# Retimed start-up loads, conv-stage weight splits, layer-norm work and tensor-engine filler transposes

A Trainium2 kernel in raw Bass, reviewed for correctness before it was run.

## The reference

~~~python
import jax, jax.numpy as jnp
from jax import lax
import numpy as np
D_MODEL = 1024
BATCH = 1
SEQ = 512
DEPTH = 2
N_MIXERS = 2
CONV_CH = D_MODEL
CONV_KERNEL = 31
GMLP_CHUNK = 128
GMLP_GROUPS = 8
GMLP_DFF = 2 * D_MODEL
GMLP_HALF = GMLP_DFF // 2
GMLP_GROUP_CH = GMLP_HALF // GMLP_GROUPS
FFN_HIDDEN = 2816
FFN_CONV = 3
DEEPNORM_ALPHA = (2.0 * DEPTH) ** 0.25
DEEPNORM_BETA = (8.0 * DEPTH) ** -0.25
LN_EPS = 1e-5
N_CONV_LAYERS = (DEPTH + 1) // 2
N_GMLP_LAYERS = DEPTH // 2
kernel_name = "hybrid_conformer_gmlp_deepnorm"
def layer_norm(x, g, b):
    xf = x.astype(jnp.float32)
    mu = jnp.mean(xf, axis=-1, keepdims=True)
    xc = xf - mu
    var = jnp.mean(xc * xc, axis=-1, keepdims=True)
    y = xc * lax.rsqrt(var + LN_EPS)
    return (y * g.astype(jnp.float32) + b.astype(jnp.float32)).astype(x.dtype)
def causal_depthwise_conv(x, w, b):
    k, c = w.shape
    y = lax.conv_general_dilated(
        x, w[:, None, :].astype(x.dtype), window_strides=(1,), padding=[(k - 1, 0)],
        dimension_numbers=("NWC", "WIO", "NWC"), feature_group_count=c)
    return y + b
def conformer_conv_module(x, w_in, b_in, w_dw, b_dw, ln_g, ln_b, w_out, b_out):
    h = x @ w_in + b_in
    a, gate = jnp.split(h, 2, axis=-1)
    h = a * jax.nn.sigmoid(gate)
    h = causal_depthwise_conv(h, w_dw, b_dw)
    h = jax.nn.silu(layer_norm(h, ln_g, ln_b))
    return h @ w_out + b_out
def chunked_spatial_gating(x, w_in, b_in, ln_g, ln_b, w_s, b_s, w_out, b_out):
    bsz, t, _ = x.shape
    z = jax.nn.gelu(x @ w_in + b_in, approximate=False)
    u, v = jnp.split(z, 2, axis=-1)
    v = layer_norm(v, ln_g, ln_b)
    n_chunks = t // GMLP_CHUNK
    v = v.reshape(bsz, n_chunks, GMLP_CHUNK, GMLP_GROUPS, GMLP_GROUP_CH)
    mask = jnp.tril(jnp.ones((GMLP_CHUNK, GMLP_CHUNK), dtype=bool))
    w_causal = jnp.where(mask[None], w_s, jnp.zeros((), w_s.dtype))
    s = jnp.einsum("gts,bnsgc->bntgc", w_causal, v) + b_s.T[:, :, None]
    s = s.reshape(bsz, t, GMLP_HALF)
    return (u * s) @ w_out + b_out
def conv_ffn(x, w_up, b_up, w_dw, b_dw, w_down, b_down):
    h = x @ w_up + b_up
    h = causal_depthwise_conv(h, w_dw, b_dw)
    g, val = jnp.split(h, 2, axis=-1)
    return (jax.nn.silu(g) * val) @ w_down + b_down
def setup_inputs(seed: int = 0) -> dict:
    key = jax.random.key(seed)
    ks = iter(jax.random.split(key, 32))
    def nrm(shape, std):
        return jax.random.normal(next(ks), shape, jnp.float32) * std
    def xavier_out(shape):
        fan_in, fan_out = shape[-2], shape[-1]
        return nrm(shape, DEEPNORM_BETA * (2.0 / (fan_in + fan_out)) ** 0.5)
    na, nb, d = N_CONV_LAYERS, N_GMLP_LAYERS, D_MODEL
    inp = {}
    inp["x"] = nrm((BATCH, SEQ, d), 1.0)
    inp["conv_w_in"] = nrm((na, d, 2 * CONV_CH), d ** -0.5)
    inp["conv_b_in"] = nrm((na, 2 * CONV_CH), 0.02)
    inp["conv_w_dw"] = nrm((na, CONV_KERNEL, CONV_CH), CONV_KERNEL ** -0.5)
    inp["conv_b_dw"] = nrm((na, CONV_CH), 0.02)
    inp["conv_ln_g"] = 1.0 + nrm((na, CONV_CH), 0.05)
    inp["conv_ln_b"] = nrm((na, CONV_CH), 0.02)
    inp["conv_w_out"] = xavier_out((na, CONV_CH, d))
    inp["conv_b_out"] = nrm((na, d), 0.02)
    inp["gmlp_w_in"] = nrm((nb, d, GMLP_DFF), d ** -0.5)
    inp["gmlp_b_in"] = nrm((nb, GMLP_DFF), 0.02)
    inp["gmlp_ln_g"] = 1.0 + nrm((nb, GMLP_HALF), 0.05)
    inp["gmlp_ln_b"] = nrm((nb, GMLP_HALF), 0.02)
    inp["gmlp_w_s"] = nrm((nb, GMLP_GROUPS, GMLP_CHUNK, GMLP_CHUNK), 0.5 * GMLP_CHUNK ** -0.5)
    inp["gmlp_b_s"] = 1.0 + nrm((nb, GMLP_GROUPS, GMLP_CHUNK), 0.1)
    inp["gmlp_w_out"] = xavier_out((nb, GMLP_HALF, d))
    inp["gmlp_b_out"] = nrm((nb, d), 0.02)
    inp["ffn_w_up"] = nrm((DEPTH, d, 2 * FFN_HIDDEN), d ** -0.5)
    inp["ffn_b_up"] = nrm((DEPTH, 2 * FFN_HIDDEN), 0.02)
    inp["ffn_w_dw"] = nrm((DEPTH, FFN_CONV, 2 * FFN_HIDDEN), FFN_CONV ** -0.5)
    inp["ffn_b_dw"] = nrm((DEPTH, 2 * FFN_HIDDEN), 0.02)
    inp["ffn_w_down"] = xavier_out((DEPTH, FFN_HIDDEN, d))
    inp["ffn_b_down"] = nrm((DEPTH, d), 0.02)
    inp["norm1_g"] = 1.0 + nrm((DEPTH, d), 0.05)
    inp["norm1_b"] = nrm((DEPTH, d), 0.02)
    inp["norm2_g"] = 1.0 + nrm((DEPTH, d), 0.05)
    inp["norm2_b"] = nrm((DEPTH, d), 0.02)
    return inp
def reference(x, conv_w_in, conv_b_in, conv_w_dw, conv_b_dw, conv_ln_g, conv_ln_b,
              conv_w_out, conv_b_out, gmlp_w_in, gmlp_b_in, gmlp_ln_g, gmlp_ln_b,
              gmlp_w_s, gmlp_b_s, gmlp_w_out, gmlp_b_out, ffn_w_up, ffn_b_up,
              ffn_w_dw, ffn_b_dw, ffn_w_down, ffn_b_down, norm1_g, norm1_b,
              norm2_g, norm2_b):
    for i in range(DEPTH):
        j = i // N_MIXERS
        if i % N_MIXERS == 0:
            y = conformer_conv_module(x, conv_w_in[j], conv_b_in[j], conv_w_dw[j], conv_b_dw[j],
                                      conv_ln_g[j], conv_ln_b[j], conv_w_out[j], conv_b_out[j])
        else:
            y = chunked_spatial_gating(x, gmlp_w_in[j], gmlp_b_in[j], gmlp_ln_g[j], gmlp_ln_b[j],
                                       gmlp_w_s[j], gmlp_b_s[j], gmlp_w_out[j], gmlp_b_out[j])
        x = layer_norm(DEEPNORM_ALPHA * x + y, norm1_g[i], norm1_b[i])
        y = conv_ffn(x, ffn_w_up[i], ffn_b_up[i], ffn_w_dw[i], ffn_b_dw[i],
                     ffn_w_down[i], ffn_b_down[i])
        x = layer_norm(DEEPNORM_ALPHA * x + y, norm2_g[i], norm2_b[i])
    return x
_drawn_inputs = setup_inputs
def setup_inputs(seed=0):
    import zlib
    import numpy as np
    out = dict(_drawn_inputs(seed))
    spreads = {}
    factors = {'conv_b_in': 8.0,
     'conv_b_dw': 6.127,
     'conv_ln_g': 4.127,
     'conv_ln_b': 8.0,
     'conv_b_out': 4.019,
     'gmlp_b_in': 8.0,
     'gmlp_ln_g': 8.0,
     'gmlp_ln_b': 42.643,
     'gmlp_b_out': 4.05,
     'ffn_b_up': 5.427,
     'ffn_b_dw': 5.555,
     'ffn_b_down': 2.798,
     'gmlp_b_s': 2.877}
    for name, (base, spread) in spreads.items():
        noise = np.random.default_rng([zlib.crc32(name.encode()), seed]).standard_normal(out[name].shape)
        drawn = base * np.exp(spread * noise) if base else spread * noise
        out[name] = __import__('jax').numpy.asarray(drawn.astype(out[name].dtype))
    for name, factor in factors.items():
        out[name] = (out[name] * factor).astype(out[name].dtype)
    return out
~~~

## The kernel before

This version passed the check below.

Parts that the change does not touch are left out, as marked.

~~~python
import concourse.bass as bass
from concourse import mybir
P = 128
D = 1024
SEQ = 512
DEPTH = 2
NT = SEQ // P
KD = D // P
HID = 2816
KH = HID // P
HALF = 512
TAPS = 31
PAD = TAPS - 1
FTAPS = 3
FPAD = FTAPS - 1
GROUPS = 8
ALPHA = (2.0 * DEPTH) ** 0.25
EPS = 1e-5
UNIT = 1024
U_CONV_IN = 0
U_CONV_OUT = U_CONV_IN + 2 * KD
U_UP0 = U_CONV_OUT + KD
U_DOWN0 = U_UP0 + 2 * KH
U_GV = U_DOWN0 + KH
U_GU = U_GV + KD
U_GOUT = U_GU + KD
U_UP1 = U_GOUT + KD
U_DOWN1 = U_UP1 + 2 * KH
UNITS = U_DOWN1 + KH
RAW = 4
RING = 4
LEAD = 3
WARM = 20
LAST = 4
EARLY = (U_UP0, U_GV, U_UP1)
IS_EARLY = [any(e <= u < e + RING for e in EARLY) for u in range(UNITS)]
IN_RING = [u for u in range(UNITS) if not IS_EARLY[u]]
PE_TAPS = [11] * (KD - 1) + [17]
DV_TAPS = [TAPS - n for n in PE_TAPS]
C_CIN_B = 0
C_CDW_W = C_CIN_B + 2 * KD
C_CDW_B = C_CDW_W + KD * TAPS
C_CLN_G = C_CDW_B + KD
C_CLN_B = C_CLN_G + KD
C_GU_B = C_CLN_B + KD
C_FUP_B = C_GU_B + KD
C_FDW_W = C_FUP_B + DEPTH * KH * 2
C_FDW_B = C_FDW_W + DEPTH * KH * 2 * FTAPS
NPAR = C_FDW_B + DEPTH * KH * 2
(R_N1G, R_N1B, R_N2G, R_N2B, R_N3G, R_N3B, R_N4G, R_N4B, R_BO1, R_BO2, R_BO3, R_BO4,
 R_GVB, R_GLG, R_GLB, R_GBS, NROW) = range(17)
def build_trunk(nc, x_tm_d, x_fm_d, weights_d, params_d, rows_d, spatial_d, out_d):
    f32 = mybir.dt.float32
    f32r = mybir.dt.float32r
    ALU = mybir.AluOpType
    ACT = mybir.ActivationFunctionType
    base = (nc.sbuf_base + 63) // 64 * 64
    at = [base]
    def place(name, shape, dt, offset=None):
# ... lines 60 to 65 left out
        return nc.alloc_sbuf_tensor_at(name, shape, dt, offset=offset)
    raw = place("raw", [P, RAW, UNIT], f32)
    wh = place("wh", [P, RING, UNIT], f32r)
    wl = place("wl", [P, RING, UNIT], f32r)
    xh = place("xh", [P, KD, SEQ], f32r)
    xl = place("xl", [P, KD, SEQ], f32r)
    res = place("res", [P, NT, D], f32)
    par = place("par", [P, NPAR], f32)
    brow = place("brow", [P, D], f32)
    ident = place("ident", [P, P], f32)
    half_m = place("half_m", [P, NT], f32)
    spare = place("spare", [P, NT], f32)
# ... lines 78 to 100 left out
    CW = PAD + SEQ
# ... lines 102 to 112 left out
    diagl = [place(f"diagl{b}", [P, PE_TAPS[KD - 2 + b], P], f32r) for b in range(2)]
    ctm = place("ctm", [P, NT, D], f32)
    slb = place("slb", [P, 2, SEQ], f32)
    assert at[0] <= hend
# ... lines 117 to 130 left out
    ps = nc.alloc_psum_tensor("ps", [P, 8, 512], f32)
# ... lines 132 to 142 left out
    w_hi = sem("w_hi")
    w_lo = sem("w_lo")
    w_used = sem("w_used")
    x_hi = sem("x_hi")
    x_lo = sem("x_lo")
    res0_ok = sem("res0_ok")
    res_ok = sem("res_ok")
# ... lines 150 to 178 left out
    PAD_TAPS = 2 * 2 * FTAPS
# ... lines 180 to 199 left out
    XC = X0 + KD
    XN = [XC + 2 * NT * (n + 1) for n in range(3)]
# ... lines 202 to 208 left out
        return wh[:, q, :], wl[:, q, :]
    def wait_split(eng, u):
        if u == U_UP0:
            eng.wait_ge(w_used, U_CONV_OUT + 4)
        elif u == U_GV:
            eng.wait_ge(w_used, U_GV - LAST)
        elif u == U_UP1:
            eng.wait_ge(sp, GROUPS)
        elif not IS_EARLY[u] and IN_RING.index(u) >= RING:
            eng.wait_ge(w_used, IN_RING[IN_RING.index(u) - RING] + 1)
    block = nc.Block()
    block.__enter__()
    @block.sync
    def _(eng):
        def load(slot, unit):
            eng.dma_start(raw[:, slot, :], weights_d[bass.ds(unit, 1), :, :].rearrange("o p n -> p (o n)")
                          ).then_inc(raw_in[slot], 16)
        load(0, 0)
        for k in range(KD):
            eng.dma_start(xraw[:, k, :], x_fm_d[:, k, :]).then_inc(xfm_in[k], 16)
        load(1, 1)
        eng.dma_start(par[:, :], params_d).then_inc(par_in, 16)
        load(2, 2)
        load(3, 3)
        eng.wait_ge(x_lo, KD)
        eng.dma_start(brow[:, :], rows_d[R_BO1:R_BO1 + 1, :].partition_broadcast(P)).then_inc(bo_in, 16)
        for t in range(NT):
            eng.dma_start(res[:, t, :], x_tm_d[t * P:(t + 1) * P, :]).then_inc(xtm_in, 16)
        eng.dma_start(grow[:, :], rows_d[R_N1G:R_N1G + 1, :].partition_broadcast(P)).then_inc(norm_in, 16)
        eng.dma_start(brow_n[:, :], rows_d[R_N1B:R_N1B + 1, :].partition_broadcast(P)).then_inc(norm_in, 16)
        with eng.Fori(1, UNITS // RAW) as i:
            for s in range(RAW):
                eng.wait_ge(w_lo, i * RAW + (s - RAW + 1))
                load(s, i * RAW + s)
        for t in range(NT):
            eng.wait_ge(x_ok, 3 * NT + t + 1)
            eng.dma_start(out_d[t * P:(t + 1) * P, :], res[:, t, :]).then_inc(out_done, 16)
        eng.wait_ge(out_done, 16 * NT)
    @block.gpsimd
    def _(eng):
        def root(k, t, n):
            eng.wait_ge(eps_ok, k + 1)
            eng.tensor_tensor(rstd[:, t:t + n], veps[:, t:t + n], half_m[:, t:t + n], ALU.pow).then_inc(rstd_ok, 1)
        def mixer_root(k, seen, t, n):
            eng.wait_ge(var_ok, seen)
            eng.tensor_scalar(veps[:, t:t + n], mv[:, t:t + n, 1], EPS, None, ALU.add).then_inc(eps_ok, 1)
            root(k, t, n)
        def norm_root(k, seen, t):
            eng.wait_ge(sq_ok, seen)
            eng.tensor_scalar(veps[:, t:t + 1], sqs[:, t:t + 1], 1.0 / D, EPS, ALU.mult, ALU.add).then_inc(eps_ok, 1)
            root(k, t, 1)
        eng.memset(half_m[:, :], -0.5).then_inc(const_ok, 1)
        eng.memset(ident[:, :], 0.0).then_inc(const_ok, 1)
        eng.wait_ge(const_ok, 2)
        eng.affine_select(out=ident[:, :], in_=ident[:, :], compare_op=ALU.not_equal, fill=1.0, base=0,
                          pattern=[[-1, P]], channel_multiplier=1).then_inc(const_ok, 1)
        eng.wait_ge(xtm_in, 16 * NT)
        eng.wait_ge(bo_in, 16)
        for t in range(NT):
            eng.tensor_scalar(res[:, t, :], res[:, t, :], ALPHA, None, ALU.mult).then_inc(res_mul, 1)
            eng.wait_ge(res_mul, t + 1)
            eng.tensor_tensor(res[:, t, :], res[:, t, :], brow[:, :], ALU.add).then_inc(res0_ok, 1)
        mixer_root(0, 1, 0, NT)
        for n in range(2):
# ... lines 273 to 279 left out
        for n in range(2, 4):
            for t in range(NT):
                norm_root(1 + (n + 1) * NT + t, n * NT + t + 1, t)
    @block.scalar
    def _(eng):
        def his(units):
            for u in units:
                if u < UNITS:
                    wait_split(eng, u)
                    eng.wait_ge(raw_in[u % RAW], 16 + u // RAW * 16)
                    eng.activation(split_at(u)[0], raw[:, u % RAW, :], ACT.Copy).then_inc(w_hi, 1)
        def row(dst, r, s):
            eng.dma_start(dst, rows_d[r:r + 1, :].partition_broadcast(P)).then_inc(s, 16)
        def table_of(func):
            eng.activation(spare[:, :], half_m[:, :], func)
        eng.wait_ge(const_ok, 1)
        def norm_rows(n):
            row(grow[:, :], R_N1G + 2 * n, norm_in)
            row(brow_n[:, :], R_N1B + 2 * n, norm_in)
        table_of(ACT.Sigmoid)
        his([0])
        for k in range(KD):
            eng.wait_ge(xfm_in[k], 16)
            eng.activation(xh[:, k, :], xraw[:, k, :], ACT.Copy).then_inc(x_hi, 1)
        his(range(1, LEAD))
        eng.wait_ge(par_in, 16)
        eng.wait_ge(const_ok, 3)
        def diagonals(j):
            if j == 0:
                eng.wait_ge(dw_ok, 2)
            if j >= 2:
                eng.wait_ge(dw_pe, j - 1)
            for q in range(PE_TAPS[j]):
                c = j * TAPS + DV_TAPS[j] + q
                eng.activation(diagh[j % 2][:, q, :], ident[:, :], ACT.Copy, scale=par[:, C_CDW_W + c:C_CDW_W + c + 1])
                last = eng.activation(diagl[j % 2][:, q, :], ident[:, :], ACT.Copy, scale=dwl[:, c:c + 1])
            last.then_inc(diag, 1)
        def ct_out(j):
            eng.wait_ge(ct_pe, j + 1)
            eng.activation(ctm[:, :, j * P:(j + 1) * P],
                           ps[:, 6 + j % 2, :].rearrange("p (t n) -> p t n", t=NT), ACT.Copy).then_inc(ct_ok, 1)
        diagonals(0)
        for j in range(KD):
            his([2 * j + LEAD])
            eng.wait_ge(w_used, 2 * j + 1)
            if j >= 1:
                eng.wait_ge(glu_s, j)
            b = C_CIN_B + KD + j
            eng.activation(sig[:, :], ps[:, 2 * j % 4, :], ACT.Sigmoid, bias=par[:, b:b + 1]).then_inc(gate_s, 1)
            his([2 * j + 1 + LEAD])
            eng.wait_ge(glu_s, j + 1)
            if j >= 2:
                eng.wait_ge(dw_pe, j - 1)
            eng.activation(gluh[:, j % 2, PAD:CW], glu[:, j % 2, PAD:CW], ACT.Copy).then_inc(glu_hi, 1)
            if j >= 2:
                ct_out(j - 2)
            if j + 1 < KD:
                diagonals(j + 1)
        eng.wait_ge(res0_ok, NT)
        row(brow[:, :], R_BO2, bo_in)
        ct_out(KD - 2)
        table_of(ACT.Silu)
        eng.wait_ge(ct_stat, 1)
        ct_out(KD - 1)
        ahead = {0: U_CONV_OUT + 3, 3: U_CONV_OUT + 4, 5: U_CONV_OUT + 5, 7: U_CONV_OUT + 6}
        for k in range(KD):
            eng.wait_ge(zt, k + 1)
            if k >= 2:
                eng.wait_ge(x_lo, X0 + k - 1)
            eng.activation(slb[:, k % 2, :], ps[:, 4 + k % 2, :], ACT.Silu, scale=par[:, C_CLN_G + k:C_CLN_G + k + 1],
                           bias=par[:, C_CLN_B + k:C_CLN_B + k + 1]).then_inc(sl, 1)
            eng.wait_ge(sl, k + 1)
            eng.activation(xh[:, k, :], slb[:, k % 2, :], ACT.Copy).then_inc(x_hi, 1)
            if k in ahead:
                his([ahead[k]])
        his([U_CONV_OUT + 7])
        his(range(U_UP0, U_UP0 + RING))
        def squared(n, t):
            eng.wait_ge(mean_ok, n * NT + t + 1)
            eng.activation(squares[:, :], res[:, t, :], ACT.Square, bias=negm[:, t:t + 1],
                           accum_out=sqs[:, t:t + 1]).then_inc(sq_ok, 1)
        def block_hi(n, t):
            for q in range(2):
                eng.wait_ge(xt, 2 * (n * NT + t) + q + 1)
                eng.activation(xh[:, 4 * q:4 * q + 4, t * P:(t + 1) * P],
                               ps[:, B0[n] + 2 * (t % 2) + q, :].rearrange("p (k n) -> p k n", k=4), ACT.Copy).then_inc(x_hi, 1)
        def norm(n):
            for t in range(NT - 1):
# ... lines 368 to 374 left out
        def ffn_up(layer, u0, bank0):
            first_tap = PAD_TAPS * (layer + 1) + 6 * KH * layer
            slot0 = IN_RING.index(u0 + RING) % RING
            def tile(i, q, ahead):
                pair = i * 2 + q
                done = first_tap + 6 * q
                ahead(2 * q)
                for v, (buf, signal) in enumerate(((gpad, g_in), (vpad, v_in))):
                    eng.wait_ge(w_used, i * 4 + (u0 + 2 * q + v + 1))
                    eng.wait_ge(tap, i * 12 + (done - 3 + 3 * v))
                    c = pair * 2 + (C_FUP_B + 2 * KH * layer + v)
                    eng.activation(buf[:, FPAD:], ps[:, bank0 + 2 * q + v, :], ACT.Identity,
                                   bias=par[:, bass.ds(c, 1)]).then_inc(signal, 1)
                    if v == 0:
                        ahead(2 * q + 1)
                eng.wait_ge(tap, i * 12 + (done + 3))
                eng.activation(gacc[:, :], gacc[:, :], ACT.Silu).then_inc(gs, 1)
                eng.wait_ge(pr, pair + (layer * KH + 1))
                eng.activation(hh[:, bass.ds(pair, 1), :].rearrange("p o n -> p (o n)"), prod[:, :], ACT.Copy).then_inc(h_hi, 1)
            for q in range(2):
                tile(0, q, lambda c: his([u0 + c + LEAD] if c else []))
            with eng.Fori(1, KH // 2) as i:
                def ahead(c):
                    slot, part = (slot0 + c + LEAD) % RING, (u0 + c + LEAD) % RAW
                    eng.wait_ge(w_used, i * 4 + (u0 + c + LEAD - RING + 1))
                    eng.wait_ge(raw_in[part], i * 16 + 16 * ((u0 + c + LEAD) // RAW + 1))
                    eng.activation(wh[:, slot, :], raw[:, part, :], ACT.Copy).then_inc(w_hi, 1)
                for q in range(2):
# ... lines 403 to 408 left out
        norm_rows(1)
        his(range(U_DOWN0 + LEAD, U_GV + RING))
        norm(1)
        eng.wait_ge(w_used, U_GV)
# ... lines 413 to 419 left out
        for h in range(2):
            for t in range(NT):
                eng.wait_ge(v_ev, h * NT + t + 1)
                eng.activation(vtm[:, t, h * HALF:(h + 1) * HALF], vtm[:, t, h * HALF:(h + 1) * HALF], ACT.Gelu).then_inc(v_gelu, 1)
                if h == 0:
                    his([U_GV + 4 + t])
            if h == 0:
                his(range(U_GU, U_GU + LEAD))
        his([U_GU + LEAD])
        eng.wait_ge(ws_m, 1)
        eng.activation(wsh[:, :, :], wsraw[:, :, :], ACT.Copy).then_inc(ws_hi, 1)
        for j in range(KD):
            eng.wait_ge(w_used, U_GU + j + 1)
            eng.activation(uu[:, j, :], ps[:, 4 + j % 4, :], ACT.Gelu, bias=par[:, C_GU_B + j:C_GU_B + j + 1]).then_inc(u_gelu, 1)
            his([U_GU + 4 + j])
            if j < NT:
                eng.wait_ge(v_n, j + 1)
# ... lines 437 to 439 left out
        for g in range(GROUPS):
# ... lines 441 to 444 left out
            if g % 2 and g >= 3:
                his([U_GOUT + 4 + (g - 3) // 2])
        his([U_GOUT + 7])
        his(range(U_UP1, U_UP1 + RING))
        norm(2)
        ffn_up(1, U_UP1, 0)
        eng.wait_ge(h_lo, 2 * KH)
        norm_rows(3)
        his(range(U_DOWN1 + LEAD, UNITS))
        norm(3)
    @block.vector
    def _(eng):
        def los(units):
            for u in units:
                if u < UNITS:
                    wait_split(eng, u)
                    eng.wait_ge(w_hi, u + 1)
                    h, l = split_at(u)
                    eng.tensor_tensor(l, raw[:, u % RAW, :], h.bitcast(f32), ALU.subtract).then_inc(w_lo, 1)
        seq = [0]
        def stat(ins):
            seq[0] += 1
            ins.then_inc(st_ok, 1)
            return seq[0]
        eng.memset(glu[:, :, 0:PAD], 0.0).then_inc(dw_ok, 1)
        eng.memset(gluh[:, :, 0:PAD].bitcast(f32), 0.0)
        eng.memset(glul[:, :, 0:PAD].bitcast(f32), 0.0)
        los([0])
        for k in range(KD):
            eng.wait_ge(x_hi, k + 1)
            eng.tensor_tensor(xl[:, k, :], xraw[:, k, :], xh[:, k, :].bitcast(f32), ALU.subtract).then_inc(x_lo, 1)
        los([1])
        eng.wait_ge(par_in, 16)
        n = stat(eng.tensor_copy(dwh[:, :], par[:, C_CDW_W:C_CDW_W + KD * TAPS]))
        eng.wait_ge(st_ok, n)
        eng.tensor_tensor(dwl[:, :], par[:, C_CDW_W:C_CDW_W + KD * TAPS], dwh[:, :].bitcast(f32), ALU.subtract).then_inc(dw_ok, 1)
        los([2])
        taps_before = 0
        for j in range(KD):
            los([2 * j + LEAD])
            eng.wait_ge(gate_s, j + 1)
            eng.wait_ge(w_used, 2 * j + 2)
            eng.scalar_tensor_tensor(out=glu[:, j % 2, PAD:CW], in0=ps[:, (2 * j + 1) % 4, :], scalar=par[:, C_CIN_B + j:C_CIN_B + j + 1],
                                     in1=sig[:, :], op0=ALU.add, op1=ALU.mult).then_inc(glu_s, 1)
            los([2 * j + 1 + LEAD])
            eng.wait_ge(glu_hi, j + 1)
            eng.tensor_tensor(glul[:, j % 2, PAD:CW], glu[:, j % 2, PAD:CW], gluh[:, j % 2, PAD:CW].bitcast(f32),
                              ALU.subtract).then_inc(glu_lo, 1)
            for k in range(DV_TAPS[j]):
                c = C_CDW_W + j * TAPS + k
                if k == 0:
                    eng.tensor_scalar(acc[:, 0, :], glu[:, j % 2, 0:SEQ], par[:, c:c + 1],
                                      par[:, C_CDW_B + j:C_CDW_B + j + 1], ALU.mult, ALU.add).then_inc(dw_tap, 1)
                elif k == 1:
                    eng.tensor_scalar(acc[:, 1, :], glu[:, j % 2, 1:1 + SEQ], par[:, c:c + 1], None, ALU.mult).then_inc(dw_tap, 1)
                else:
                    eng.wait_ge(dw_tap, taps_before + k - 1)
                    eng.scalar_tensor_tensor(out=acc[:, k % 2, :], in0=glu[:, j % 2, k:k + SEQ], scalar=par[:, c:c + 1],
                                             in1=acc[:, k % 2, :], op0=ALU.mult, op1=ALU.add).then_inc(dw_tap, 1)
            taps_before += DV_TAPS[j]
            if j in (5, 6):
                eng.wait_ge(ct_ok, 4)
                for t in (2 * j - 10, 2 * j - 9):
                    stat(eng.bn_stats(stats[:, t, 0, :], ctm[:, t, 0:HALF]))
            if j == KD - 1:
                eng.wait_ge(ct_ok, KD - 1)
                for t in range(NT):
                    stat(eng.bn_stats(stats[:, t, 1, :], ctm[:, t, HALF:D - P]))
            eng.wait_ge(dw_tap, taps_before)
            n = stat(eng.tensor_tensor(acc[:, 0, :], acc[:, 0, :], acc[:, 1, :], ALU.add))
            eng.wait_ge(st_ok, n)
            eng.wait_ge(dw_pe, j + 1)
            if j >= 2:
                eng.wait_ge(ct_pe, j - 1)
            eng.tensor_tensor(cbuf[:, j % 2, :], acc[:, 0, :], ps[:, 4 + j % 2, :], ALU.add).then_inc(conv_c, 1)
        eng.wait_ge(ct_pe, KD)
        for t in range(NT):
            ins = eng.bn_stats(stats[:, t, 2, :], ps[:, 6 + (KD - 1) % 2, t * P:(t + 1) * P])
        ins.then_inc(ct_stat, 1)
        eng.wait_ge(ct_stat, 1)
        for t in range(NT):
            ins = eng.bn_aggr(mv[:, t, :], stats[:, t, :, :].rearrange("p a b -> p (a b)"))
        ins.then_inc(var_ok, 1)
        eng.wait_ge(var_ok, 1)
        eng.wait_ge(rstd_ok, 1)
        eng.wait_ge(ct_ok, KD)
        for h in range(4):
            for t in range(NT):
                c = ctm[:, t, 2 * h * P:2 * (h + 1) * P]
                eng.tensor_scalar(c, c, mv[:, t, 0:1], rstd[:, t:t + 1], ALU.subtract, ALU.mult).then_inc(zc, 1)
        ahead = {0: U_CONV_OUT + 3, 3: U_CONV_OUT + 4, 5: U_CONV_OUT + 5, 7: U_CONV_OUT + 6}
        for k in range(KD):
            eng.wait_ge(x_hi, X0 + k + 1)
            eng.tensor_tensor(xl[:, k, :], slb[:, k % 2, :], xh[:, k, :].bitcast(f32), ALU.subtract).then_inc(x_lo, 1)
            if k in ahead:
                los([ahead[k]])
        los([U_CONV_OUT + 7])
        def half_sum(n, t, h):
            r = res[:, t, h * HALF:(h + 1) * HALF]
            bank = (B1 if h else B0)[n] + t
            return stat(eng.scalar_tensor_tensor(out=r, in0=ps[:, bank, :], scalar=1.0, in1=r, op0=ALU.mult, op1=ALU.add,
                                                 accum_out=sums[:, t, h:h + 1]))
        def first_halves(n, u_half):
            eng.wait_ge(w_used, u_half)
            if n == 0:
                eng.wait_ge(res0_ok, NT)
            for t in range(NT):
                half_sum(n, t, 0)
        def second_half(n, t, u_end):
            if t < NT - 1:
                eng.wait_ge(blk, blk_of[n] + t + 1)
            else:
                eng.wait_ge(w_used, u_end)
            eng.wait_ge(st_ok, half_sum(n, t, 1))
            eng.tensor_scalar(negm[:, t:t + 1], sums[:, t, 0:1], sums[:, t, 1:2], -1.0 / D, ALU.add, ALU.mult).then_inc(mean_ok, 1)
            if t == 0:
                eng.wait_ge(norm_in, 32 * (n + 1))
            eng.wait_ge(mean_ok, n * NT + t + 1)
            eng.scalar_tensor_tensor(out=scaled[:, :], in0=res[:, t, :], scalar=negm[:, t:t + 1], in1=grow[:, :],
                                     op0=ALU.add, op1=ALU.mult).then_inc(nrm, 1)
            eng.wait_ge(nrm, n * NT + t + 1)
            eng.wait_ge(rstd_ok, 1 + n * NT + t + 1 + (NT if n >= 2 else 0))
            eng.scalar_tensor_tensor(out=res[:, t, :], in0=scaled[:, :], scalar=rstd[:, t:t + 1], in1=brow_n[:, :],
                                     op0=ALU.mult, op1=ALU.add).then_inc(x_ok, 1)
        def block_lo(n, t):
            for q in range(2):
                eng.wait_ge(x_hi, XC + n * 2 * NT + 2 * t + q + 1)
                eng.tensor_tensor(xl[:, 4 * q:4 * q + 4, t * P:(t + 1) * P],
                                  ps[:, B0[n] + 2 * (t % 2) + q, :].rearrange("p (k n) -> p k n", k=4),
                                  xh[:, 4 * q:4 * q + 4, t * P:(t + 1) * P].bitcast(f32), ALU.subtract).then_inc(x_lo, 1)
        def norm(n, u_end):
            for t in range(NT - 1):
# ... lines 577 to 583 left out
        def residual(n):
            eng.wait_ge(bo_in, 16 * (n + 1))
            for t in range(NT):
                eng.scalar_tensor_tensor(out=res[:, t, :], in0=res[:, t, :], scalar=ALPHA, in1=brow[:, :],
                                         op0=ALU.mult, op1=ALU.add).then_inc(res_ok, 1)
        def ffn_up(layer, u0):
# ... lines 590 to 595 left out
            def tile(i, q, ahead):
                pair = i * 2 + q
                done = first_tap + 6 * q
                ahead(2 * q)
                for v, (buf, sums_v, signal) in enumerate(((gpad, gacc, g_in), (vpad, vacc, v_in))):
                    eng.wait_ge(signal, pair + (layer * KH + 1))
                    cb = pair * 2 + (C_FDW_B + 2 * KH * layer + v)
                    for k in range(FTAPS):
                        cw = pair * (2 * FTAPS) + (C_FDW_W + FTAPS * (2 * KH * layer + v) + FTAPS - 1 - k)
                        off = FPAD - k
                        if k == 0:
                            eng.tensor_scalar(sums_v[:, :], buf[:, off:off + SEQ], par[:, bass.ds(cw, 1)], par[:, bass.ds(cb, 1)],
                                              ALU.mult, ALU.add).then_inc(tap, 1)
                        else:
                            eng.wait_ge(tap, i * 12 + (done + 3 * v + k))
                            eng.scalar_tensor_tensor(out=sums_v[:, :], in0=buf[:, off:off + SEQ], scalar=par[:, bass.ds(cw, 1)],
                                                     in1=sums_v[:, :], op0=ALU.mult, op1=ALU.add).then_inc(tap, 1)
                eng.wait_ge(tap, i * 12 + (done + 6))
                eng.wait_ge(gs, pair + (layer * KH + 1))
                eng.tensor_tensor(prod[:, :], gacc[:, :], vacc[:, :], ALU.mult).then_inc(pr, 1)
                ahead(2 * q + 1)
                eng.wait_ge(h_hi, pair + (layer * KH + 1))
                eng.tensor_tensor(hl[:, bass.ds(pair, 1), :].rearrange("p o n -> p (o n)"), prod[:, :],
                                  hh[:, bass.ds(pair, 1), :].rearrange("p o n -> p (o n)").bitcast(f32), ALU.subtract).then_inc(h_lo, 1)
            for q in range(2):
                tile(0, q, lambda c: los([u0 + c + LEAD] if c else []))
            residual(2 * layer + 1)
            with eng.Fori(1, KH // 2) as i:
                def ahead(c):
                    slot, part = (slot0 + c + LEAD) % RING, (u0 + c + LEAD) % RAW
                    eng.wait_ge(w_hi, i * 4 + (u0 + c + LEAD + 1))
                    eng.tensor_tensor(wl[:, slot, :], raw[:, part, :], wh[:, slot, :].bitcast(f32), ALU.subtract).then_inc(w_lo, 1)
                for q in range(2):
                    tile(i, q, ahead)
        def ffn_down(n, u0):
            los(range(u0 + LEAD, u0 + KH // 2 + RING))
            first_halves(n, u0 + KH // 2)
            los(range(u0 + KH // 2 + RING, u0 + KH + (RING if n < 3 else 0)))
            norm(n, u0 + KH)
        first_halves(0, U_CONV_OUT + 4)
# ... lines 636 to 640 left out
        for h in range(2):
            for t in range(NT):
# ... lines 643 to 646 left out
                cols = slice(h * HALF, (h + 1) * HALF)
                eng.tensor_tensor(vtm[:, t, cols], ps[:, 4 - 4 * h + t, :], gvrow[:, cols], ALU.add).then_inc(v_ev, 1)
                if h == 0:
                    los([U_GV + 4 + t])
# ... lines 651 to 678 left out
        def gated(g):
            eng.wait_ge(sp, g + 1)
            bias = bsrow[:, g:g + 1, :].broadcast_to([P, NT, P])
            s_g = ps[:, g % 4, :].rearrange("p (n t) -> p n t", n=NT)
            eng.tensor_tensor(s_g, s_g, bias, ALU.add).then_inc(sp_b, 1)
            eng.wait_ge(sp_b, g + 1)
            eng.wait_ge(u_gelu, g + 1)
            eng.tensor_tensor(uu[:, g, :], ps[:, g % 4, :], uu[:, g, :], ALU.mult).then_inc(us_s, 1)
        los(range(U_GU + 8, U_GU + 10))
        gated(0)
        gated(1)
        los(range(U_GU + 10, U_GU + 12))
        for g in range(GROUPS):
            if g >= 2:
# ... lines 693 to 695 left out
            if g % 2 and g >= 3:
                los([U_GOUT + 4 + (g - 3) // 2])
        los([U_GOUT + 7])
        first_halves(2, U_GOUT + 4)
        los(range(U_UP1, U_UP1 + RING))
        norm(2, U_UP1)
        ffn_up(1, U_UP1)
        ffn_down(3, U_DOWN1)
    @block.tensor
    def _(eng):
        def up(w, bank, cols=slice(0, SEQ), before=None):
            w_h, w_l = w
            for k in range(KD):
                if before is not None:
                    before(k)
                a, b = w_h[:, k * P:(k + 1) * P], w_l[:, k * P:(k + 1) * P]
                eng.matmul(ps[:, bank, cols], a, xh[:, k, cols], start=(k == 0), stop=False)
                eng.matmul(ps[:, bank, cols], a, xl[:, k, cols], start=False, stop=False)
                mm = eng.matmul(ps[:, bank, cols], b, xh[:, k, cols], start=False, stop=(k == KD - 1))
            return mm
        def down(u, c, t, bank, st_h, st_l, k, first, last):
            h, l = split_at(u)
            w_h, w_l = h[:, c * HALF:(c + 1) * HALF], l[:, c * HALF:(c + 1) * HALF]
            s_h, s_l = st_h[:, k, t * P:(t + 1) * P], st_l[:, k, t * P:(t + 1) * P]
            eng.matmul(ps[:, bank + t, :], s_h, w_h, start=first, stop=False)
            eng.matmul(ps[:, bank + t, :], s_h, w_l, start=False, stop=False)
            return eng.matmul(ps[:, bank + t, :], s_l, w_h, start=False, stop=last)
        def down_by_k(u0, n, bank, st_h, st_l, k0, kn, before=None):
            for i in range(n):
                eng.wait_ge(w_lo, u0 + i + 1)
                for c in range(2):
                    k = k0 + 2 * i + c
                    if before is not None:
                        before(k)
                    for t in range(NT):
                        mm = down(u0 + i, c, t, bank, st_h, st_l, k, k == 0, k == kn - 1)
                mm.then_inc(w_used, 1)
        def down_by_block(u0, n, bank, st_h, st_l, k0, kn, after, before=None):
            for t in range(NT):
                if before is not None:
                    before(t)
                for i in range(n):
                    if t == 0:
                        eng.wait_ge(w_lo, u0 + i + 1)
                    for c in range(2):
                        k = k0 + 2 * i + c
                        mm = down(u0 + i, c, t, bank, st_h, st_l, k, k == 0, k == kn - 1)
                    if t == NT - 1:
                        mm.then_inc(w_used, 1)
# ... lines 745 to 747 left out
        def unit_conv(u):
            j = u // 2
            eng.wait_ge(w_lo, u + 1)
            if j >= 2:
                eng.wait_ge(glu_s if u % 2 else gate_s, j - 1)
            def before(k):
                if u == 0:
                    eng.wait_ge(x_lo, k + 1)
            up(split_at(u), u % 4, before=before).then_inc(w_used, 1)
        def taps(j):
            eng.wait_ge(glu_lo, j + 1)
            eng.wait_ge(diag, j + 1)
            if j >= 2:
                eng.wait_ge(conv_c, j - 1)
            b, n = j % 2, PE_TAPS[j]
            for q in range(n):
                k = DV_TAPS[j] + q
                eng.matmul(ps[:, 4 + b, :], diagh[b][:, q, :], gluh[:, b, k:k + SEQ], start=(q == 0), stop=False)
                eng.matmul(ps[:, 4 + b, :], diagh[b][:, q, :], glul[:, b, k:k + SEQ], start=False, stop=False)
                mm = eng.matmul(ps[:, 4 + b, :], diagl[b][:, q, :], gluh[:, b, k:k + SEQ], start=False, stop=(q == n - 1))
            mm.then_inc(dw_pe, 1)
        def to_tm(j):
            eng.wait_ge(conv_c, j + 1)
            if j >= 2:
                eng.wait_ge(ct_ok, j - 1)
            for t in range(NT):
                mm = eng.transpose(ps[:, 6 + j % 2, t * P:(t + 1) * P], cbuf[:, j % 2, t * P:(t + 1) * P], ident[:, :])
            mm.then_inc(ct_pe, 1)
        eng.wait_ge(const_ok, 3)
        for _ in range(WARM):
            eng.transpose(ps[:, 7, 0:P], ident[:, :], ident[:, :])
        for j in range(KD + 2):
            if j < KD:
                unit_conv(2 * j)
            if j >= 2:
                to_tm(j - 2)
            if 1 <= j <= KD:
                taps(j - 1)
            if j < KD:
                unit_conv(2 * j + 1)
        def to_fm(k):
            if k % 2 == 0:
                eng.wait_ge(zc, NT * (k // 2 + 1))
            if k >= 2:
                eng.wait_ge(sl, k - 1)
            for t in range(NT):
                mm = eng.transpose(ps[:, 4 + k % 2, t * P:(t + 1) * P], ctm[:, t, k * P:(k + 1) * P], ident[:, :])
            mm.then_inc(zt, 1)
        def conv_tile(k):
            if k == 0:
                to_fm(0)
                to_fm(1)
            elif k + 1 < KD:
                to_fm(k + 1)
            eng.wait_ge(x_lo, X0 + k + 1)
        def block_fm(n, t):
            eng.wait_ge(x_ok, n * NT + t + 1)
            for q in range(2):
                if t >= 2:
                    eng.wait_ge(x_lo, XC + n * 2 * NT + 2 * (t - 2) + q + 1)
                elif t == 0 and q == 0:
                    eng.wait_ge(mean_ok, n * NT + 1)
                for k in range(4):
                    mm = eng.transpose(ps[:, B0[n] + 2 * (t % 2) + q, k * P:(k + 1) * P],
                                       res[:, t, (4 * q + k) * P:(4 * q + k + 1) * P], ident[:, :])
                mm.then_inc(xt, 1)
        def after(n):
            def f(t):
                if t == 2 and n < 3:
                    block_fm(n, 0)
                    block_fm(n, 1)
                if t == 3 and n < 3:
                    block_fm(n, 2)
            return f
        def wait_x(n, t):
            eng.wait_ge(x_lo, XC + n * 2 * NT + 2 * (t + 1))
        down_by_k(U_CONV_OUT, 4, 0, xh, xl, 0, KD, conv_tile)
        down_by_block(U_CONV_OUT + 4, 4, 4, xh, xl, 0, KD, after(0))
        def ffn(layer, n, u_up, u_down):
            wait_x(n - 1, 2)
            early = (NT - 1) * P
            for c in range(2):
                eng.wait_ge(w_lo, u_up + c + 1)
                up(split_at(u_up + c), B1[n - 1] + c, slice(0, early))
            block_fm(n - 1, 3)
            wait_x(n - 1, 3)
            for c in range(4):
                eng.wait_ge(w_lo, u_up + c + 1)
                up(split_at(u_up + c), B1[n - 1] + c, slice(early if c < 2 else 0, SEQ)).then_inc(w_used, 1)
            slot0 = IN_RING.index(u_up + RING) % RING
            with eng.Fori(1, KH // 2) as i:
                for c in range(4):
                    eng.wait_ge(w_lo, i * 4 + (u_up + c + 1))
                    eng.wait_ge(tap, i * 12 + (PAD_TAPS * layer + 6 * KH * layer + 3 * c + 1))
                    slot = (slot0 + c) % RING
# ... lines 843 to 854 left out
        def spatial(g):
# ... lines 856 to 860 left out
            for n in range(NT):
                o = ps[:, g % 4, n * P:(n + 1) * P]
                a, b = vh[:, n, g * P:(g + 1) * P], vl[:, n, g * P:(g + 1) * P]
                eng.matmul(o, a, wsh[:, g, :], start=True, stop=False)
# ... lines 865 to 867 left out
        for j in range(KD):
            eng.wait_ge(w_lo, U_GU + j + 1)
            if j < 4:
                eng.wait_ge(v_ev, j + 1)
            else:
                eng.wait_ge(u_gelu, j - 3)
            up(split_at(U_GU + j), 4 + j % 4).then_inc(w_used, 1)
# ... lines 875 to 887 left out
def kernel(**inputs):
    import numpy as np
    import concourse.bacc as bacc
    from concourse.bass_utils import run_bass_kernel_spmd
    a = {k: np.asarray(v) for k, v in inputs.items()}
# ... lines 893 to 931 left out
    args = [nc.dram_tensor(k, v.shape, mybir.dt.from_np(v.dtype), kind="ExternalInput").ap() for k, v in arrays.items()]
    out = nc.dram_tensor("d_out", (SEQ, D), mybir.dt.float32, kind="ExternalOutput").ap()
# ... lines 934 to 937 left out
~~~

## The change

The change removes idle time in the Conformer convolution stage. Weight units 4 to 7 are loaded as soon as their raw slots are free, with the residual tiles interleaved between them, and the loop of loads then starts at trip 2. Scalar and vector work that is not yet needed (first diagonals, some weight splits, the last pair of normalised channel blocks) moves off the critical path. Dummy transposes fill the tensor engine's gaps so that its clock stays up.

~~~diff
--- before.py
+++ after.py
@@ -29,9 +29,8 @@
 UNITS = U_DOWN1 + KH
 RAW = 4
 RING = 4
 LEAD = 3
-WARM = 20
 LAST = 4
 EARLY = (U_UP0, U_GV, U_UP1)
 IS_EARLY = [any(e <= u < e + RING for e in EARLY) for u in range(UNITS)]
 IN_RING = [u for u in range(UNITS) if not IS_EARLY[u]]
@@ -229,15 +228,17 @@
         load(1, 1)
         eng.dma_start(par[:, :], params_d).then_inc(par_in, 16)
         load(2, 2)
         load(3, 3)
-        eng.wait_ge(x_lo, KD)
+        for u in range(RAW, 2 * RAW):
+            eng.wait_ge(w_lo, u - RAW + 1)
+            load(u - RAW, u)
+            t = u - RAW
+            eng.dma_start(res[:, t, :], x_tm_d[t * P:(t + 1) * P, :]).then_inc(xtm_in, 16)
         eng.dma_start(brow[:, :], rows_d[R_BO1:R_BO1 + 1, :].partition_broadcast(P)).then_inc(bo_in, 16)
-        for t in range(NT):
-            eng.dma_start(res[:, t, :], x_tm_d[t * P:(t + 1) * P, :]).then_inc(xtm_in, 16)
         eng.dma_start(grow[:, :], rows_d[R_N1G:R_N1G + 1, :].partition_broadcast(P)).then_inc(norm_in, 16)
         eng.dma_start(brow_n[:, :], rows_d[R_N1B:R_N1B + 1, :].partition_broadcast(P)).then_inc(norm_in, 16)
-        with eng.Fori(1, UNITS // RAW) as i:
+        with eng.Fori(2, UNITS // RAW) as i:
             for s in range(RAW):
                 eng.wait_ge(w_lo, i * RAW + (s - RAW + 1))
                 load(s, i * RAW + s)
         for t in range(NT):
@@ -300,9 +301,9 @@
         his([0])
         for k in range(KD):
             eng.wait_ge(xfm_in[k], 16)
             eng.activation(xh[:, k, :], xraw[:, k, :], ACT.Copy).then_inc(x_hi, 1)
-        his(range(1, LEAD))
+        his(range(1, LEAD + 1))
         eng.wait_ge(par_in, 16)
         eng.wait_ge(const_ok, 3)
         def diagonals(j):
             if j == 0:
@@ -317,21 +318,26 @@
         def ct_out(j):
             eng.wait_ge(ct_pe, j + 1)
             eng.activation(ctm[:, :, j * P:(j + 1) * P],
                            ps[:, 6 + j % 2, :].rearrange("p (t n) -> p t n", t=NT), ACT.Copy).then_inc(ct_ok, 1)
-        diagonals(0)
         for j in range(KD):
-            his([2 * j + LEAD])
+            if j > 0:
+                his([2 * j + LEAD])
             eng.wait_ge(w_used, 2 * j + 1)
             if j >= 1:
                 eng.wait_ge(glu_s, j)
             b = C_CIN_B + KD + j
             eng.activation(sig[:, :], ps[:, 2 * j % 4, :], ACT.Sigmoid, bias=par[:, b:b + 1]).then_inc(gate_s, 1)
-            his([2 * j + 1 + LEAD])
+            if j == 0:
+                diagonals(0)
+            else:
+                his([2 * j + 1 + LEAD])
             eng.wait_ge(glu_s, j + 1)
             if j >= 2:
                 eng.wait_ge(dw_pe, j - 1)
             eng.activation(gluh[:, j % 2, PAD:CW], glu[:, j % 2, PAD:CW], ACT.Copy).then_inc(glu_hi, 1)
+            if j == 0:
+                his([1 + LEAD])
             if j >= 2:
                 ct_out(j - 2)
             if j + 1 < KD:
                 diagonals(j + 1)
@@ -480,17 +486,21 @@
         eng.tensor_tensor(dwl[:, :], par[:, C_CDW_W:C_CDW_W + KD * TAPS], dwh[:, :].bitcast(f32), ALU.subtract).then_inc(dw_ok, 1)
         los([2])
         taps_before = 0
         for j in range(KD):
-            los([2 * j + LEAD])
+            if j < KD - 1:
+                los([2 * j + LEAD])
             eng.wait_ge(gate_s, j + 1)
             eng.wait_ge(w_used, 2 * j + 2)
             eng.scalar_tensor_tensor(out=glu[:, j % 2, PAD:CW], in0=ps[:, (2 * j + 1) % 4, :], scalar=par[:, C_CIN_B + j:C_CIN_B + j + 1],
                                      in1=sig[:, :], op0=ALU.add, op1=ALU.mult).then_inc(glu_s, 1)
-            los([2 * j + 1 + LEAD])
+            if 0 < j < KD - 1:
+                los([2 * j + 1 + LEAD])
             eng.wait_ge(glu_hi, j + 1)
             eng.tensor_tensor(glul[:, j % 2, PAD:CW], glu[:, j % 2, PAD:CW], gluh[:, j % 2, PAD:CW].bitcast(f32),
                               ALU.subtract).then_inc(glu_lo, 1)
+            if j == 0:
+                los([1 + LEAD])
             for k in range(DV_TAPS[j]):
                 c = C_CDW_W + j * TAPS + k
                 if k == 0:
                     eng.tensor_scalar(acc[:, 0, :], glu[:, j % 2, 0:SEQ], par[:, c:c + 1],
@@ -501,11 +511,11 @@
                     eng.wait_ge(dw_tap, taps_before + k - 1)
                     eng.scalar_tensor_tensor(out=acc[:, k % 2, :], in0=glu[:, j % 2, k:k + SEQ], scalar=par[:, c:c + 1],
                                              in1=acc[:, k % 2, :], op0=ALU.mult, op1=ALU.add).then_inc(dw_tap, 1)
             taps_before += DV_TAPS[j]
-            if j in (5, 6):
+            if j == 5:
                 eng.wait_ge(ct_ok, 4)
-                for t in (2 * j - 10, 2 * j - 9):
+                for t in range(NT):
                     stat(eng.bn_stats(stats[:, t, 0, :], ctm[:, t, 0:HALF]))
             if j == KD - 1:
                 eng.wait_ge(ct_ok, KD - 1)
                 for t in range(NT):
@@ -516,27 +526,33 @@
             eng.wait_ge(dw_pe, j + 1)
             if j >= 2:
                 eng.wait_ge(ct_pe, j - 1)
             eng.tensor_tensor(cbuf[:, j % 2, :], acc[:, 0, :], ps[:, 4 + j % 2, :], ALU.add).then_inc(conv_c, 1)
+        los([U_CONV_OUT + 1])
         eng.wait_ge(ct_pe, KD)
         for t in range(NT):
             ins = eng.bn_stats(stats[:, t, 2, :], ps[:, 6 + (KD - 1) % 2, t * P:(t + 1) * P])
         ins.then_inc(ct_stat, 1)
         eng.wait_ge(ct_stat, 1)
         for t in range(NT):
             ins = eng.bn_aggr(mv[:, t, :], stats[:, t, :, :].rearrange("p a b -> p (a b)"))
         ins.then_inc(var_ok, 1)
+        los([U_CONV_OUT + 2])
         eng.wait_ge(var_ok, 1)
         eng.wait_ge(rstd_ok, 1)
         eng.wait_ge(ct_ok, KD)
-        for h in range(4):
+        def normalized(pair):
             for t in range(NT):
-                c = ctm[:, t, 2 * h * P:2 * (h + 1) * P]
+                c = ctm[:, t, 2 * pair * P:2 * (pair + 1) * P]
                 eng.tensor_scalar(c, c, mv[:, t, 0:1], rstd[:, t:t + 1], ALU.subtract, ALU.mult).then_inc(zc, 1)
+        for pair in range(3):
+            normalized(pair)
         ahead = {0: U_CONV_OUT + 3, 3: U_CONV_OUT + 4, 5: U_CONV_OUT + 5, 7: U_CONV_OUT + 6}
         for k in range(KD):
             eng.wait_ge(x_hi, X0 + k + 1)
             eng.tensor_tensor(xl[:, k, :], slb[:, k % 2, :], xh[:, k, :].bitcast(f32), ALU.subtract).then_inc(x_lo, 1)
+            if k == 1:
+                normalized(3)
             if k in ahead:
                 los([ahead[k]])
         los([U_CONV_OUT + 7])
         def half_sum(n, t, h):
@@ -772,11 +788,13 @@
                 eng.wait_ge(ct_ok, j - 1)
             for t in range(NT):
                 mm = eng.transpose(ps[:, 6 + j % 2, t * P:(t + 1) * P], cbuf[:, j % 2, t * P:(t + 1) * P], ident[:, :])
             mm.then_inc(ct_pe, 1)
+        def busy(n, bank):
+            for _ in range(n):
+                eng.transpose(ps[:, bank, 0:P], ident[:, :], ident[:, :])
         eng.wait_ge(const_ok, 3)
-        for _ in range(WARM):
-            eng.transpose(ps[:, 7, 0:P], ident[:, :], ident[:, :])
+        busy(26, 7)
         for j in range(KD + 2):
             if j < KD:
                 unit_conv(2 * j)
             if j >= 2:
@@ -784,8 +802,9 @@
             if 1 <= j <= KD:
                 taps(j - 1)
             if j < KD:
                 unit_conv(2 * j + 1)
+        busy(32, 0)
         def to_fm(k):
             if k % 2 == 0:
                 eng.wait_ge(zc, NT * (k // 2 + 1))
             if k >= 2:
@@ -796,8 +815,9 @@
         def conv_tile(k):
             if k == 0:
                 to_fm(0)
                 to_fm(1)
+                busy(16, 0)
             elif k + 1 < KD:
                 to_fm(k + 1)
             eng.wait_ge(x_lo, X0 + k + 1)
         def block_fm(n, t):
~~~

## The check

The check is the build for the chip, then a run in the instruction-level simulator with its race detector on. The run must end, and the outputs must be finite and agree with the reference within bounds. The ways it can end:

A. it passes
B. a data race: two accesses to the same memory (SBUF, PSUM or DRAM) that nothing orders, a PSUM bank conflict among them
C. a semaphore race: a wait that different increments can meet, or an increment or clear that is not ordered with a wait and can change what the wait sees
D. deadlock or hang: instructions wait on each other for ever, whether the build finds the cycle, the simulator stops, or the run times out
E. NaN or inf turns up in an output or on the way
F. wrong values: finite, but they differ from the reference by more than the check allows
G. a read of memory that was never written or still holds another tile's data, or an access out of bounds
H. the build refuses the kernel: no space, an operand or instruction that the hardware rules do not allow, or a check of the builder such as low-precision accumulation
I. the chip stops the program with an error

## The review, before the run

**Raw slots and loads.** The unrolled loads cover u = 4..7. Each waits `w_lo >= u - RAW + 1`, so the low split of unit u-4 has read the slot, and that split itself waited on `w_hi`. `Fori(2, UNITS // RAW)` resumes at unit 8 with wait 5 and ends at unit 179. Each `raw_in[slot]` still steps 16, 32, 48, matching `16 + u // RAW * 16`.

**The removed `wait_ge(x_lo, KD)`.** This deserves the least trust, because xraw's placement is not shown. The loads of `brow`, `grow` and `brow_n` now follow `w_lo >= 4`. Vector issues `los([1])` after all eight xl subtractions, so `w_lo >= 2` already implies `x_lo = 8`. `res[:, 0, :]` goes out on `w_lo >= 1`, before the x split is finished. It would race only if `xraw` lay over `res`. `res` is placed in the common area with no saved offset, and its first other user is gpsimd, which waits `xtm_in >= 64`. The risk is small but not excluded.

**Unit order.** `los` waits `w_hi >= u + 1`, so both engines must keep unit order.
- Scalar: 0; 1, 2, 3; 4 at j=0; 5, 6 at j=1; up to 17, 18 at j=7; then 19 onward.
- Vector: 0; 1; 2; 3, 4 at j=0; up to 15, 16 at j=6; 17 after the loop; 18 after `bn_aggr`; 19 at k=0.
- No unit is missing or repeated.

**Deadlock at j=0.** Scalar's `diagonals(0)` needs `dw_ok` 2, which vector gives before it waits for `gate_s`. Scalar then needs `glu_s` 1, which needs `w_used` 2 and therefore only `w_lo` 2. `his([4])` follows `gluh`, and `los([4])` follows `glul`, so neither holds back `gluh` or `glul`. `taps(0)` gets `diag` 1 and `glu_lo` 1.

**Deadlock at j=7 and after.** `his([17])` and `his([18])` need loads gated by `w_lo` 14 and 15. Vector reached 17 at j=6. The last `unit_conv` needs `w_lo` 16. `his([21])` and `his([22])` need `w_lo` 18 and 19, given by the two moved splits before the k loop. Slots 1 and 2 of `wl` are free at `w_used` 14 and 15.

**Batch statistics.** At j=5 all four `bn_stats` read `ctm[:, t, 0:HALF]` after `ct_ok >= 4`. Scalar's `ct_out(3)` at its j=5 supplies that and needs only `conv_c` 4. `stat` counts at build time, so the `st_ok` waits follow.

**Normalised blocks.** Three pairs give `zc` = 12, and `normalized(3)` after k=1 gives 16. `to_fm(4)` needs 12 and `to_fm(6)` needs 16. Reaching vector k=1 needs only `zt` 2, so there is no cycle. `ct_ok >= KD` covers columns 768 to 1023. `rstd` is not rewritten until norm 0, which needs later vector work, and `mv` not before it.

**Filler transposes.** `busy(26, 7)` precedes any use of bank 7. For `busy(32, 0)`, bank 0's last conv unit is 12, read by scalar's sigmoid at j=6 (`gate_s` 7). Vector waits that, then raises `conv_c`, and `to_tm(7)` waits `conv_c >= 8` before the filler. No other engine touches bank 0 at that point. `busy(16, 0)` runs before the k=0 matmuls, whose `start=(k == 0)` overwrites the bank. By the Trainium skill's PSUM page, a `first_mm` matmul clears the written bits and overwrites, so nothing from the filler is summed.

**Diagonals and sig.** `sig` is written after `w_used >= 1`, and unit 0 waited every `x_lo`. `diagonals(0)` keeps its `dw_ok` wait. Buffers aliased to the x staging area stay safe here.

**Numerics and build.** The bn chunks stay 512, 384 and 128, and no arithmetic changes. No buffer is added. `WARM` has no other visible use.

A 89%, B 5%, C 1%, D 2%, E 0.5%, F 1%, G 0.5%, H 1%, I 0%

Forecast: A

## The result

The version passed the check.

## Which parts matter

Each of these was run through the same check:

- the change without its part at lines 33 to 239 (from `WARM = 20`) of the kernel before: passed the check
- the change without its part at lines 304 to 329 (from `his(range(1, LEAD))`) of the kernel before: failed with a data race ("RaceCondition: Single-core race (core 0) / WRITE(wh_50) without proper synchronization with prior op WRITE(wh_50) which is Activation instruction #37, but this WRITE is only synchronized with Activation instructions through #36. / Prior Instruction I-356 : ACT Activation wait:S[raw_in0]>=32 out=[dt.float32r@wh_50_set:[[4096, 128], [1, 1024]]] in=[dt.float32@raw_49_set:[[4096, 128], [1, 1024]], 0, 1, 0] func=ActivationFunctionType.Copy  update:S[w_hi]++1")
- the change without its part at lines 334 to 489 (from `if j >= 2:`) of the kernel before: failed with a data race ("RaceCondition: Single-core race (core 0) / WRITE(wl_51) without proper synchronization with prior op WRITE(wl_51) which is DVE instruction #19, but this WRITE is only synchronized with DVE instructions through #18. / Prior Instruction I-1371 : DVE TensorTensor wait:S[w_hi]>=5 out=[dt.float32r@wl_51_set:[[4096, 128], [1, 1024]]] in=[dt.float32@raw_49_set:[[4096, 128], [1, 1024]], dt.float32@wh_50_set:[[4096, 128], [1, 1024]]] op=AluOpType.subtract  update:S[w_lo]++1")

## Why

The version holds because every weight unit is still split exactly once per engine, in ascending order, and the moved scalar and vector work keeps its waits.

**Unit splits.** Scalar's split of unit u raises `w_hi`, and vector's `los` waits `eng.wait_ge(w_hi, u + 1)`. The count carries no unit name, so both engines must visit the same units in the same order.
- Scalar now does 0, then 1 to 3 from `his(range(1, LEAD + 1))`, then 4 from `his([1 + LEAD])` after `gluh`. It does 5 and 6 in trip j=1, and so on to 17 and 18 in trip 7.
- Vector does 0, 1 and 2, then 3 and 4 in trip 0, and so on to 15 and 16 in trip 6. After the loop it does 17, then 18 after `bn_aggr`.

Two runs with a part left out decide this point.
- Without the scalar part from `his(range(1, LEAD))`, `his([2 * j + 1 + LEAD])` is unconditional and splits unit 4 in trip 0. The kept `his([1 + LEAD])` then splits it again. The report shows two writes of `wh_50`, the earlier one waiting `S[raw_in0]>=32`. That value is unit 4's, by `16 + u // RAW * 16`.
- Without the part from `if j >= 2:`, scalar loses its only split of unit 4, and vector runs `los([4])` twice in trip 0. The report names `wl_51`, with a prior instruction waiting `S[w_hi]>=5`, which is unit 4's wait. Scalar's split of unit 5 can meet that wait, so by reading, the low part would also be taken against an old `wh`. Wrong values were not reached, because the race came first.

**Loads.** Units 4 to 7 wait `eng.wait_ge(w_lo, u - RAW + 1)`, and `Fori(2, UNITS // RAW)` resumes at unit 8. Keeping `Fori(1, ...)` beside the unrolled loads would load units 4 to 7 twice (not run). The kernel without this part passed, so the other parts do not need it. The full version passed with the detector on, so dropping `eng.wait_ge(x_lo, KD)` caused no reported race. Vector's program order gives a reason for the later loads: `w_lo` 2 comes after all eight `xl` subtractions. Unit 4's own load and `res[:, 0, :]` leave on `w_lo` 1.

**Delayed normalisation.** Three pairs bring `zc` to 12, and `normalized(3)` after k=1 brings it to 16. `to_fm(6)` is called from `conv_tile(5)` and waits `zc` 16. Vector reaches k=1 with `zt` 2, which `to_fm(0)` and `to_fm(1)` give. Placed after k=6 instead, it would deadlock (not run). The tensor engine would wait for `zc` 16 in `to_fm(6)`, before it raises `zt` to 7. Scalar would wait for `zt` 7, and vector for scalar's `x_hi` of k=6, before reaching `normalized(3)`.

**Filler transposes.** `busy(32, 0)` follows `to_tm(7)`, which waits `eng.wait_ge(conv_c, j + 1)`. Vector raises `conv_c` to 8 only after it has waited `gate_s` 7, scalar's last read of bank 0 in the convolution loop. The first accumulation there uses `start=(k == 0)`, so filler data is overwritten. Bank 7 would have been unsafe at that place: vector's last `bn_stats` and scalar's `ct_out(KD - 1)` read it with no wait by the tensor engine (not run).

**Not settled.** No run isolates the statistics at j=5, the moved `normalized(3)` or the fillers. The placements of `xraw`, `grow` and `brow_n` are left out, so whether any overlay exists there is unknown from the page.

## On a chip

A pass does not show that the fillers keep the tensor engine's clock up. The Trainium skill's page "TensorE: Matmul & The Clock Gate" says transpose mode does not count as busy work in the same way as matmuls, so the intended gain is open. No chip run or timing is shown.

## The review in hindsight

The forecast was right. The deciding step was "No unit is missing or repeated", reached by listing the units of scalar and vector trip by trip. Both failing runs break exactly that list: unit 4 is split twice by scalar in one, and skipped by scalar and doubled by vector in the other.

The review put its least trust in the removed `x_lo` wait. The full version passed with it removed and a run passed with it restored, so the check found no fault at that place. Its reasoning from `w_lo >= 2` to `x_lo = 8` was good, and the remaining doubt was tied fairly to placement lines that are left out.

One line is too short. For the statistics at j=5 it says `ct_out(3)` "needs only `conv_c` 4". In scalar's program order that copy also stands behind `eng.wait_ge(glu_s, j + 1)` and `eng.wait_ge(dw_pe, j - 1)` of the same trip. Vector raises that `glu_s` earlier in its own trip 5, and it waited for that `dw_pe` before it raised `conv_c` 4, so the conclusion stands, but the printed argument skips those waits.

## What to carry to other kernels

When work units are moved between places in two engines' programs, list the units each engine visits, trip by trip, and require the same ascending list with no gap and no repeat. A counting semaphore cannot tell one unit from another: in the runs above, leaving out one half of such a move made a unit be split twice, and the check stopped on two writes to one ring slot by the same engine. Treat the producer's and the consumer's edits as one change.
